# A change to a kernel

A Trainium2 kernel in raw Bass. Each change is traced through the code before it is run; then its result is given, and at the end why.

## The inputs

From the reference program:

~~~python
D_MODEL = 1024
BATCH = 1
SEQ = 256
DEPTH = 1
DEC_BATCH = 8
DEC_SEQ = 16
PAST_LEN = 512
CHUNK = 64
D_CONV_A = D_MODEL
D_CONV_B = D_MODEL
K_A = 3
K_B = 31
N_GROUPS = 4
EXPERTS_PER_GROUP = 8
N_EXPERTS = N_GROUPS * EXPERTS_PER_GROUP
TOP_K_IN_GROUP = 2
D_EXPERT = D_MODEL // 2
RMS_EPS = 1e-6
LN_EPS = 1e-5
SPLITS = (D_CONV_A, 2 * D_CONV_A, 3 * D_CONV_A, 3 * D_CONV_A + D_CONV_B, 3 * D_CONV_A + 2 * D_CONV_B)
IN_COLS = 3 * D_CONV_A + 2 * D_CONV_B + 2 * D_MODEL
kernel_name = "hybrid_shortconv_conformer_hmoe_stream_step"
_drawn_inputs = setup_inputs
def setup_inputs(seed: int = 0) -> dict:
    key = jax.random.key(seed)
    ks = jax.random.split(key, 32)
    f32 = jnp.float32
    nrm = lambda k, shape, s: jax.random.normal(k, shape, f32) * s
    L = DEPTH
    return {
        "x_prompt": nrm(ks[0], (BATCH, SEQ, D_MODEL), 1.0),
        "x_sample": nrm(ks[1], (DEC_BATCH, DEC_SEQ, D_MODEL), 1.0),
        "cache_conv_a": nrm(ks[2], (L, DEC_BATCH, K_A - 1, D_CONV_A), 1.0),
        "cache_conv_b": nrm(ks[3], (L, DEC_BATCH, K_B - 1, D_CONV_B), 1.0),
        "norm1_g": 1.0 + nrm(ks[4], (L, D_MODEL), 0.02),
        "w_in": nrm(ks[5], (L, D_MODEL, IN_COLS), D_MODEL ** -0.5),
        "gate_b": nrm(ks[6], (L, 2 * D_MODEL), 0.02),
        "conv_a_w": nrm(ks[7], (L, K_A, D_CONV_A), K_A ** -0.5),
        "w_out_a": nrm(ks[8], (L, D_CONV_A, D_MODEL), D_CONV_A ** -0.5),
        "conv_b_w": nrm(ks[9], (L, K_B, D_CONV_B), K_B ** -0.5),
        "conv_b_b": nrm(ks[10], (L, D_CONV_B), 0.02),
        "ln_b_g": 1.0 + nrm(ks[11], (L, D_CONV_B), 0.02),
        "ln_b_b": nrm(ks[12], (L, D_CONV_B), 0.02),
        "w_out_b": nrm(ks[13], (L, D_CONV_B, D_MODEL), D_CONV_B ** -0.5),
        "b_out_b": nrm(ks[14], (L, D_MODEL), 0.02),
        "w_o": nrm(ks[15], (L, D_MODEL, D_MODEL), D_MODEL ** -0.5),
        "norm2_g": 1.0 + nrm(ks[16], (L, D_MODEL), 0.02),
        "router_group_w": nrm(ks[17], (L, D_MODEL, N_GROUPS), D_MODEL ** -0.5),
        "router_group_b": nrm(ks[18], (L, N_GROUPS), 0.01),
        "router_expert_w": nrm(ks[19], (L, D_MODEL, N_EXPERTS), D_MODEL ** -0.5),
        "router_expert_b": nrm(ks[20], (L, N_EXPERTS), 0.01),
        "exp_w_gate": nrm(ks[21], (L, N_EXPERTS, D_MODEL, D_EXPERT), D_MODEL ** -0.5),
        "exp_w_up": nrm(ks[22], (L, N_EXPERTS, D_MODEL, D_EXPERT), D_MODEL ** -0.5),
        "exp_w_down": nrm(ks[23], (L, N_EXPERTS, D_EXPERT, D_MODEL), D_EXPERT ** -0.5),
        "final_norm_g": 1.0 + nrm(ks[24], (D_MODEL,), 0.02),
    }
def setup_inputs(seed=0):
    import zlib
    import numpy as np
    out = dict(_drawn_inputs(seed))
    spreads = {}
    factors = {'gate_b': 4.36,
     'ln_b_g': 10.735,
     'ln_b_b': 4.188,
     'b_out_b': 3.543,
     'router_group_b': 14.795,
     'router_expert_b': 11.376,
     'final_norm_g': 8.146,
     'norm2_g': 2.94}
    for name, (base, spread) in spreads.items():
        noise = np.random.default_rng([zlib.crc32(name.encode()), seed]).standard_normal(out[name].shape)
        drawn = base * np.exp(spread * noise) if base else spread * noise
        out[name] = __import__('jax').numpy.asarray(drawn.astype(out[name].dtype))
    for name, factor in factors.items():
        out[name] = (out[name] * factor).astype(out[name].dtype)
    return out
~~~

## The kernel

This version passes the check below. Parts that the changes do not touch are left out, as marked.

~~~python
from contextlib import ExitStack
import concourse.bass as bass
from concourse import mybir
F32 = mybir.dt.float32
F32R = mybir.dt.float32r
I32 = mybir.dt.int32
U32 = mybir.dt.uint32
BF16 = mybir.dt.bfloat16
ALU = mybir.AluOpType
ACT = mybir.ActivationFunctionType
AX = mybir.AxisListType
P = 128
def trunk_program(nc, x_prompt, x_sample, cache_a, cache_b, norm1_g, w_in, gate_b, conv_a_w, w_out_a, conv_b_w,
                  conv_b_b, ln_b_g, ln_b_b, w_out_b, b_out_b, w_o, norm2_g, group_w, group_b, expert_w, expert_b,
                  w_gate, w_up, w_down, final_g, y_prompt, y_sample, new_a_prompt, new_a_sample, new_b_prompt,
                  new_b_sample):
    D = x_prompt.shape[2]
    NP = x_prompt.shape[1]
    NS, TS = x_sample.shape[0], x_sample.shape[1]
    N = NP + NS * TS
    NT = N // P
    KB = D // P
    KA_TAPS, KB_TAPS = conv_a_w.shape[1], conv_b_w.shape[1]
    HA, HB = KA_TAPS - 1, KB_TAPS - 1
    NE, DE = w_gate.shape[1], w_gate.shape[3]
    NG = group_w.shape[2]
    EPG = NE // NG
    HK = DE // P
    T = 64
    HALF = 512
    RING = 6
    MAX_ITEMS = NE + 2 * N // T
    R = NG + NE
    BIG = 1.0e30
    PA = HA + NP
    SA = HA + TS
    PB, SB = HB + NP, HB + TS
    WA, WB = PA + NS * SA, PB + NS * SB
    SECTION = {"B": 0, "C": 1, "H": 2, "GA": 3, "GB": 4, "gA": 5, "gB": 6}
    CHUNKS = [("GB", 0), ("GA", 0), ("GB", 1), ("GA", 1), ("C", 0), ("H", 0), ("C", 1), ("H", 1), ("B", 0),
              ("B", 1), ("Wa", 0), ("Wa", 1), ("gA", 0), ("gA", 1), ("gB", 0), ("gB", 1), ("Wb", 0), ("Wb", 1),
              ("Wo", 0), ("Wo", 1)]
    NCH = len(CHUNKS)
    GROUPS = []
# ... lines 45 to 47 left out
    UNITS = 2 * NCH
    UK = KB // 2
    NW = 3
    BY_ACT = ("GB", "C", "Wa", "gA", "gB")
    CHUNK_END = [1 + max(i for i, x in enumerate(GROUPS) if x[2] == q) for q in range(NCH)]
    NBANK = 4
    def group(s, m):
        return [i for i, x in enumerate(GROUPS) if x[0] == s and x[1] == m][0]
    AUX = [("vec", 0, "dve")]
# ... lines 57 to 59 left out
    OUT_TILES = ["ap", "as", "bp", "bs0", "bs1"]
    AUX += [("new", j, "act") for j in range(2 * len(OUT_TILES))]
    AUX += [("mean", 0, "dve"), ("var", 0, "dve")]
    AUX += [("x2T", k, "act" if k % 2 else "dve") for k in range(KB)]
    AUX += [("logit", 0, "dve"), ("pos", 0, "dve"), ("table", 0, "dve")]
    HEAD = 7
    PRODUCTS = {q: [] for q in range(NCH)}
    head = [("b", m, tap) for tap in range(1, HEAD) for m in range(KB // 2, KB)]
    for q, n in ((4, 8), (5, 8), (7, 8)):
# ... lines 69 to 73 left out
    NPS = 4
    SLICES = {2: 4, 3: 5, 4: 4, 5: 5, 6: 4, 7: 5, 8: 4, 9: 5, 10: 5, 11: 5, 12: 5, 13: 4}
    MEAN_AT, VAR_AT, NEW_AT = 13, 14, 9
    def aux(name, j=0):
        return AUX.index([a for a in AUX if a[0] == name and a[1] == j][0])
    V_N1, V_GATE, V_CA, V_CB = 0, 1, 3, 3 + KA_TAPS
    V_CBB = V_CB + KB_TAPS
    V_LNG, V_LNB, V_BO = V_CBB + 1, V_CBB + 2, V_CBB + 3
    NV = V_BO + 1
    y_rows = nc.dram_tensor("expert_rows", (MAX_ITEMS * T, D), F32, kind="Internal").ap()
    with ExitStack() as ctx:
        def sb(name, shape, dt=F32):
            return ctx.enter_context(nc.sbuf_tensor(name, shape, dt))
        def sem(name):
            return ctx.enter_context(nc.semaphore(name))
        bank = [ctx.enter_context(nc.psum_tensor(f"bank{i}", [P, 512], F32)) for i in range(8)]
# ... lines 90 to 92 left out
        same = sb("same", [P, 4 * KB * N])
        def at(name, shape, dt, offset):
            return nc.alloc_sbuf_tensor_at(name, shape, dt, offset=offset)
        UNIT = 4 * UK * HALF
        ACTS = 4 * KB * N
# ... lines 98 to 105 left out
        x2T = at("x2T", [P, KB, N], F32, same_at)
        cva = at("cva", [P, KB, N], F32, same_at + ACTS)
# ... lines 108 to 110 left out
        n_tok = at("n_tok", [P, NT, D], F32, same_at + 3 * ACTS)
        merged = at("merged", [P, KB, N], F32, same_at + 3 * ACTS)
        merged_lo = at("merged_lo", [P, KB, N], F32R, same_at + 3 * ACTS)
        x_tok = sb("x_tok", [P, NT, D])
# ... lines 115 to 122 left out
        ident = sb("ident", [P, P])
        ones = sb("ones", [P, P])
        before = sb("before", [P, P])
        iota = sb("iota", [P, T])
        small = sb("small", [P, 48])
        rbias = sb("rbias", [P, R])[:, :]
        down_rank = sb("down_rank", [P, NE])[:, :]
        table = sb("table", [1, 2 * NE + 1], I32)
        ua_k = ua[:, :].rearrange("p (k n) -> p k n", k=KB)
        ub_k = ub[:, :].rearrange("p (k n) -> p k n", k=KB)
        def ua_new(m, tap):
            s = ua_k[:, m, PA:WA].rearrange("p (s n) -> p s n", s=NS)
            return ua_k[:, m, tap:tap + NP], s[:, :, tap:tap + TS]
        def ub_new(m, tap):
            s = ub_k[:, m, PB:WB].rearrange("p (s n) -> p s n", s=NS)
            return ub_k[:, m, tap:tap + NP], s[:, :, tap:tap + TS]
        def both(t):
            return t[:, 0:NP], t[:, NP:N].rearrange("p (s n) -> p s n", s=NS)
# ... lines 141 to 151 left out
        hid = cvb[:, 5:7, :].rearrange("p k n -> p (k n)")[0:T, 0:DE]
        hidT = cvb[:, 7, 0:HK * T].rearrange("p (k t) -> p k t", k=HK)
        y_half = stage[:, 0, 0:HALF]
        rowsA = x2T[:, :, :].rearrange("p k n -> p (k n)").rearrange("p (i d) -> p i d", d=D)
        rowsB = cva[:, :, :].rearrange("p k n -> p (k n)").rearrange("p (i d) -> p i d", d=D)
        rt = tmp[:, :, :].rearrange("p k n -> p (k n)")
        cols = [0]
        def scratch(n, rows=P):
            a = rt[0:rows, cols[0]:cols[0] + n]
            cols[0] += n
            return a
# ... lines 163 to 182 left out
        consts = sem("consts")
        hist_zero = sem("hist_zero")
        ssq_ready = sem("ssq_ready")
        root_in = sem("root_in")
        root_out = sem("root_out")
# ... lines 188 to 192 left out
        act_aux = sem("act_aux")
        dve_aux = sem("dve_aux")
# ... lines 195 to 207 left out
        tables_ready = sem("tables_ready")
# ... lines 209 to 215 left out
        hidT_ready = sem("hidT_ready")
        part_ready = [sem(f"part{i}_ready") for i in range(3)]
        rest_ready = sem("rest_ready")
        blank_zero = sem("blank_zero")
        sig_ready = sem("sig_ready")
        hid_ready = sem("hid_ready")
        down_done = sem("down_done")
        y_ready = sem("y_ready")
        y_stored = [sem(f"y_stored{i}") for i in range(2)]
        slots_ready = sem("slots_ready")
        all_stored = sem("all_stored")
        rows_in = [sem(f"rows_in{i}") for i in range(2 * NT)]
        final_ready = sem("final_ready")
        y_out = sem("y_out")
        def wait_group_read(eng, g):
            by_act = GROUPS[g][0] in BY_ACT
            n = sum((x[0] in BY_ACT) == by_act for x in GROUPS[:g + 1])
            eng.wait_ge(act_grp if by_act else dve_grp, n)
        def wait_aux_read(eng, a):
            n = sum(x[2] == AUX[a][2] for x in AUX[:a + 1])
            eng.wait_ge(act_aux if AUX[a][2] == "act" else dve_aux, n)
        def wait_unit_used(eng, u):
            if u % 2:
                eng.wait_ge(grp_done, CHUNK_END[u // 2])
            else:
                eng.wait_ge(half_done, u // 2 + 1)
        def product_number(kind, m, tap):
            order = [x for q in range(NCH) for x in PRODUCTS[q]]
            return order.index((kind, m, tap)) + 1
# ... lines 245 to 250 left out
        def wide(slot):
            return ring[slot][:, :].rearrange("p (k c) -> p k c", k=KB)
        def deep(slot):
            return ring[slot][:, :].rearrange("p (k c) -> p k c", k=HK)
# ... lines 255 to 265 left out
        coef = [scratch(NT) for _ in range(2)]
        psum_g = scratch(NT)
        slot_f = [scratch(NT) for _ in range(2)]
        slot_rem = scratch(2 * NT).rearrange("p (c i) -> p c i", c=2)
        slot_u32 = [scratch(NT).bitcast(U32) for _ in range(2)]
        cnt = scratch(1, NE)
        ntile = scratch(1, NE)
        ntile_b = scratch(P, NE)
# ... lines 274 to 276 left out
        OUT_ROWS = [HA, NS * HA, HB, NS // 2 * HB, NS // 2 * HB]
        nbs = new_b_sample.rearrange("l s h d -> (l s h) d")
        OUT_DST = [new_a_prompt.rearrange("l b h d -> (l b h) d"), new_a_sample.rearrange("l s h d -> (l s h) d"),
                   new_b_prompt.rearrange("l b h d -> (l b h) d"), nbs[0:NS // 2 * HB, :], nbs[NS // 2 * HB:, :]]
        PRODUCT_COUNT = sum(len(x) for x in PRODUCTS.values())
        CONV_B_OPS = KB * (2 * KB_TAPS - HEAD)
        ACT_AUX_NEW = sum(x[2] == "act" for x in AUX[:aux("mean")])
        WO_LAST = [[i for i, x in enumerate(GROUPS) if x == ("Wo", t, NCH - 1)][0] for t in range(NT)]
        XE = bank[0][:, 0:KB * T]
        G, U = bank[1][0:T, :], bank[1][T:2 * T, :]
        HT = bank[2][:, 0:HK * T]
        Y = bank[3]
        block = ctx.enter_context(nc.Block())
        @block.sync
        def _(sp):
            sp.dma_start(x_tok[:, 0:NP // P, :], x_prompt[0].rearrange("(i p) d -> p i d", p=P)).then_inc(x_in, 16)
            sp.dma_start(x_tok[:, NP // P, :], x_sample.rearrange("s t d -> (s t) d")).then_inc(x_in, 16)
            sp.wait_ge(vec_in, 16 * 8)
            for u in range(UNITS):
                (s, half), k0 = CHUNKS[u // 2], u % 2 * UK
                if u >= NW:
                    sp.wait_ge(lo_ready, u - NW + 1)
                w, c0 = (w_sq[s], half * HALF) if s in w_sq else (w_in_k, SECTION[s] * D + half * HALF)
                sp.dma_start(raw[u % NW][:, :, :], w[:, k0:k0 + UK, c0:c0 + HALF]).then_inc(unit_in[u % NW], 16)
            def expert_weights(e, par, first):
                for c in range(3):
                    slot = 3 * par + c
                    if first:
                        sp.wait_ge(lo_ready, UNITS)
                        if slot:
                            sp.wait_ge(grp_done, len(GROUPS))
                    else:
                        sp.wait_ge([gate_up_done, gate_up_done, down_done][c], last_item)
                    dst, src = (deep(slot), w_dn) if c == 2 else (wide(slot), w_gu[c])
                    sp.dma_start(dst, src[e, :, :, :] if first else
                                 src[bass.ds(e, 1), :, :, :].rearrange("e p k c -> p (e k) c"))\
                      .then_inc(weights_in[slot], 16)
            expert_weights(0, 0, True)
            expert_weights(1, 1, True)
            sp.wait_ge(tables_ready, 1)
            with sp.Fori(1, NE // 2) as pair:
                for par in range(2):
                    last_item = sp.value_load(table[0:1, bass.ds(pair * 2 + (NE + par - 1), 1)], min_val=1, max_val=MAX_ITEMS)
                    expert_weights(pair * 2 + par, par, False)
        @block.gpsimd
        def _(pool):
            pool.memset(ident[:], 0.0).then_inc(consts, 1)
            pool.memset(ones[:], 1.0).then_inc(consts, 1)
            pool.wait_ge(consts, 2)
            pool.affine_select(out=ident[:], in_=ident[:], pattern=[[1, P]], compare_op=ALU.not_equal, fill=1.0,
                               base=0, channel_multiplier=-1).then_inc(consts, 1)
            pool.affine_select(out=before[:], in_=ones[:], pattern=[[1, P]], compare_op=ALU.is_gt, fill=0.0,
                               base=0, channel_multiplier=-1).then_inc(consts, 1)
            pool.iota(iota[:], pattern=[[1, T]], base=0, channel_multiplier=0,
                      allow_small_or_imprecise_dtypes=True).then_inc(consts, 1)
# ... lines 332 to 335 left out
            def low_part(u):
                pool.wait_ge(hi_ready, u + 1)
                if u >= NW:
                    wait_unit_used(pool, u - NW)
                pool.tensor_tensor(w_lo[u % NW][:, :, :], raw[u % NW][:, :, :], w_hi[u % NW][:, :, :].bitcast(F32),
                                   ALU.subtract).then_inc(lo_ready, 1)
            low_part(0)
            low_part(1)
            for q, (s, half) in enumerate(CHUNKS):
# ... lines 345 to 360 left out
                            .then_inc(in_lo_ready, 1)
                if 2 * q + 3 < UNITS and not todo:
                    low_part(2 * q + 3)
                if q == 1:
                    wait_aux_read(pool, aux("xT", KB - 1))
                    pool.memset(n_tok[:, NT - 1, :], 0.0).then_inc(blank_zero, 1)
                    pool.wait_ge(blank_zero, 1)
                    for h in range(2):
                        pool.dma_start(
                            y_rows[NE * T:MAX_ITEMS * T, h * HALF:(h + 1) * HALF].rearrange("(a p) d -> p a d", p=P),
                            n_tok[:, NT - 1, 0:HALF].unsqueeze(1).to_broadcast([P, (MAX_ITEMS - NE) * T // P, HALF]))\
                            .then_inc(y_stored[h], 16)
                for m in range(4 * half, 4 * half + 4):
                    if s == "B":
                        pool.wait_ge(in_hi_ready, m + 1)
# ... lines 376 to 390 left out
                pool.wait_ge(part_ready[1], i + 1)
                pool.tensor_tensor(parts[2][:, i, :], n_tok[:, i, :], parts[1][:, i, :], ALU.subtract)\
                    .then_inc(part_ready[2], 1)
            pool.wait_ge(tables_ready, 1)
            for h in range(2):
                pool.wait_ge(y_stored[h], 16)
            items = pool.value_load(table[0:1, 2 * NE:2 * NE + 1], min_val=NE, max_val=MAX_ITEMS)
            with pool.Fori(0, items) as i:
                pool.wait_ge(y_ready, i + 1)
                for h in range(2):
                    pool.dma_start(y_rows[bass.ds(i * T, T), h * HALF:(h + 1) * HALF], y_half[h * T:(h + 1) * T, :])\
                        .then_inc(y_stored[h], 16)
            pool.wait_ge(slots_ready, 1)
            pool.wait_ge(all_stored, 1)
            for i in range(NT):
                for c in range(2):
                    pool.indirect_dma_start(
                        out=(rowsA if c == 0 else rowsB)[:, i, :], out_offset=None, in_=y_rows,
                        in_offset=bass.IndirectOffsetOnAxis(ap=slot_u32[c][:, i:i + 1], axis=0))\
                        .then_inc(rows_in[2 * i + c], 16)
        @block.scalar
        def _(act):
            rows = [(V_N1, norm1_g), (V_GATE, gate_b.rearrange("l (a d) -> (l a) d", d=D)),
# ... lines 414 to 423 left out
            def read_aux(a):
                name, j, eng = AUX[a]
                if eng != "act":
                    return
                b = bank[4 + a % 4]
                act.wait_ge(aux_done, a + 1)
                if name == "cb":
                    t, mh = j // 2, j % 2
                    for m in range(4):
                        dst = ub_k[:, 4 * mh + m, PB:WB].rearrange("p (s n) -> p s n", s=NS)[
                            :, 4 * t:4 * t + 4, 0:HB]
                        src = b[:, m * 4 * HB:(m + 1) * 4 * HB].rearrange("p (s n) -> p s n", s=4)
                        last = act.activation(dst, src, ACT.Copy)
                    last.then_inc(act_aux, 1)
                elif name == "new":
                    t, half = j // 2, j % 2
                    n = OUT_ROWS[t]
                    if t < 2 and half == 0:
                        wait_aux_read(act, aux("ca"))
                    if t >= 2 and half == 0:
                        act.wait_ge(stage_out[t % 2], 16 * (t // 2))
                    act.activation(stage[0:n, t % 2, half * 512:(half + 1) * 512], b[0:n, :], ACT.Copy)\
                       .then_inc(act_aux, 1)
                    if half == 1:
                        wait_aux_read(act, a)
                        act.dma_start(OUT_DST[t], stage[0:n, t % 2, :]).then_inc(stage_out[t % 2], 16)
                elif name == "x2T":
                    act.activation(x2T[:, j, :], b[:, 0:N], ACT.Copy).then_inc(act_aux, 1)
            def high_part(u):
                act.wait_ge(unit_in[u % NW], 16 * (u // NW + 1))
                if u >= NW:
                    wait_unit_used(act, u - NW)
                act.activation(w_hi[u % NW][:, :, :], raw[u % NW][:, :, :], ACT.Copy).then_inc(hi_ready, 1)
# ... lines 457 to 469 left out
            def form_product(kind, m, tap):
                n = product_number(kind, m, tap)
                if n > NPS:
                    act.wait_ge(product_added, n - NPS)
                src, v = (ua_new, V_CA) if kind == "a" else (ub_new, V_CB)
                for x, y in zip(src(m, tap), both(product[:, (n - 1) % NPS, :])):
                    last = act.activation(y, x, ACT.Copy, scale=vec[:, m, v + tap:v + tap + 1])
                last.then_inc(product_ready, 1)
            def high_in(m, src):
                act.activation(in_hi[:, m, :], src, ACT.Copy).then_inc(in_hi_ready, 1)
            for q, (s, half) in enumerate(CHUNKS):
# ... lines 481 to 525 left out
                for g in [i for i, x in enumerate(GROUPS) if x[2] == q]:
# ... lines 527 to 537 left out
                    elif s == "Wa":
                        if m == 0:
                            act.wait_ge(aux_done, aux("mean"))
                            for h in range(2):
                                act.wait_ge(y_stored[h], 16)
                        act.activation(merged[:, m, :], b, ACT.Copy).then_inc(act_grp, 1)
                    elif s == "gA":
                        if m < 4:
# ... lines 546 to 589 left out
            for i in range(NT):
                act.wait_ge(rest_ready, i + 1)
                act.activation(parts[1][:, i, :], n_tok[:, i, :], ACT.Copy).then_inc(part_ready[1], 1)
            act.wait_ge(tables_ready, 1)
            items = act.value_load(table[0:1, 2 * NE:2 * NE + 1], min_val=NE, max_val=MAX_ITEMS)
            xe_f = xe.rearrange("p k t -> p (k t)")
            act.wait_ge(gathered, 1)
            act.activation(xe_f, XE, ACT.Copy).then_inc(xe_ready, 1)
            with act.Fori(0, items) as i:
# ... lines 599 to 602 left out
                act.wait_ge(gathered, i + 2)
                act.activation(xe_f, XE, ACT.Copy).then_inc(xe_ready, 1)
            for i in range(NT):
                act.wait_ge(final_ready, i + 1)
                if i:
                    act.wait_ge(ssq_ready, 2 * NT + i)
                act.activation(junk, x_tok[:, i, :], ACT.Square, accum_out=small[:, 16 + i:17 + i]).then_inc(ssq_ready, 1)
            act.wait_ge(root_in, 4)
            act.activation(small[:, 24:24 + NT], small[:, 20:20 + NT], ACT.Sqrt).then_inc(root_out, 1)
            for i in range(NT):
                act.wait_ge(normed, 2 * NT + i + 1)
                dst = y_prompt[0, i * P:(i + 1) * P, :] if i < NP // P else y_sample.rearrange("s t d -> (s t) d")
# ... lines 615 to 619 left out
        def _(dve):
            chain = [0]
            def link(ins):
                chain[0] += 1
                ins.then_inc(dve_chain, 1)
                dve.wait_ge(dve_chain, chain[0])
            def rms_scale(n_ssq, n_root, src, mid, root, inv):
                dve.wait_ge(ssq_ready, n_ssq)
                dve.tensor_scalar(mid, src, 1.0 / D, 1e-6, ALU.mult, ALU.add).then_inc(root_in, 1)
                dve.wait_ge(root_out, n_root)
                link(dve.reciprocal(inv, root))
# ... lines 631 to 634 left out
            def read_aux(a):
                name, j, eng = AUX[a]
                if eng != "dve":
                    return
                b = bank[4 + a % 4]
                dve.wait_ge(aux_done, a + 1)
                if name == "vec":
                    dve.tensor_copy(vec[:, :, :].rearrange("p k v -> p (k v)"), b[:, 0:KB * NV]).then_inc(dve_aux, 1)
                elif name == "xT":
                    dve.wait_ge(dve_aux, 1)
                    dve.wait_ge(x_hi_ready, j + 1)
                    dve.scalar_tensor_tensor(x_lo[:, j, :], b[:, 0:N], vec[:, j, V_N1:V_N1 + 1],
                                             x_hi[:, j, :].bitcast(F32), ALU.mult, ALU.subtract).then_inc(dve_aux, 1)
                elif name == "ca":
                    for m in range(KB):
                        dst = ua_k[:, m, PA:WA].rearrange("p (s n) -> p s n", s=NS)[:, :, 0:HA]
                        src = b[:, m * NS * HA:(m + 1) * NS * HA].rearrange("p (s n) -> p s n", s=NS)
                        last = dve.tensor_copy(dst, src)
                    last.then_inc(dve_aux, 1)
                elif name == "x2T":
                    dve.tensor_copy(x2T[:, j, :], b[:, 0:N]).then_inc(dve_aux, 1)
# ... lines 656 to 755 left out
            def spread(col, n):
                return col.unsqueeze(2).to_broadcast([P, NT, n])
            def first_max(values, n, best, hot_out, ta):
                link(dve.tensor_reduce(best, values, AX.X, ALU.max))
                link(dve.tensor_tensor(ta, values, spread(best, n), ALU.is_equal))
                link(dve.tensor_tensor(ta, ta, down_rank[:, 0:n].unsqueeze(1).to_broadcast([P, NT, n]), ALU.mult))
                link(dve.tensor_reduce(psum_g, ta, AX.X, ALU.max))
                link(dve.tensor_tensor(hot_out, ta, spread(psum_g, n), ALU.is_equal))
            dve.wait_ge(consts, 6)
            first_max(lg[:, :, 0:NG], NG, gmax, ghot, t0[:, :, 0:NG])
            link(dve.tensor_tensor(gexp, lg[:, :, 0:NG], spread(gmax, NG), ALU.subtract))
            gpen = t1[:, :, 0:NG]
# ... lines 768 to 783 left out
            link(dve.tensor_tensor(coef[1], coef[1], psum_g, ALU.mult))
            link(dve.reciprocal(coef[0], coef[1]))
            link(dve.tensor_tensor(coef[1], dexp, coef[0], ALU.mult))
            a = aux("pos")
            b = bank[4 + a % 4]
            dve.wait_ge(aux_done, a + 1)
            link(dve.tensor_copy(cnt, b[0:NE, NT * NE:NT * NE + 1]))
# ... lines 791 to 802 left out
            for c in range(2):
                link(dve.tensor_tensor(t1, t0, hot[c], ALU.mult))
                link(dve.tensor_reduce(slot_f[c], t1, AX.X, ALU.add))
                link(dve.tensor_copy(slot_rem[:, c, :], slot_f[c]))
                link(dve.tensor_copy(slot_u32[c], slot_f[c]))
            dve.tensor_copy(small[:, 44:45], small[:, 12:13]).then_inc(slots_ready, 1)
            def pick_tokens():
                for i in range(NT):
                    dve.tensor_scalar(pick[:, i, :], iota[:, :], slot_rem[:, 0, i:i + 1], None, ALU.is_equal)\
                       .then_inc(pick_half, 1)
                for i in range(NT):
                    dve.wait_ge(pick_half, pick_base + i + 1)
                    last = dve.scalar_tensor_tensor(pick[:, i, :], iota[:, :], slot_rem[:, 1, i:i + 1],
                                                    pick[:, i, :], ALU.is_equal, ALU.add)
                last.then_inc(picked, 1)
                dve.wait_ge(picked, pick_n + 1)
                dve.tensor_scalar(slot_rem, slot_rem, -float(T), None, ALU.add).then_inc(rem_ready, 1)
                dve.wait_ge(rem_ready, pick_n + 1)
            dve.wait_ge(tables_ready, 1)
            dve.wait_ge(stage_out[0], 48)
            items = dve.value_load(table[0:1, 2 * NE:2 * NE + 1], min_val=NE, max_val=MAX_ITEMS)
            pick_base, pick_n = 0, 0
            pick_tokens()
            dve.wait_ge(gathered, 1)
            pick_base, pick_n = NT, 1
            pick_tokens()
            with dve.Fori(0, items) as i:
                dve.wait_ge(sig_ready, i + 1)
                dve.tensor_tensor(hid, U, sig, ALU.mult).then_inc(hid_ready, 1)
                dve.wait_ge(gathered, i + 2)
                pick_base, pick_n = NT * i + 2 * NT, i + 2
                pick_tokens()
                dve.wait_ge(down_done, i + 1)
                for h in range(2):
                    dve.wait_ge(y_stored[h], 16 * i + 16)
                dve.tensor_copy(y_half, Y[:, :]).then_inc(y_ready, 1)
            for h in range(2):
                dve.wait_ge(y_stored[h], 16 * items + 16)
            dve.tensor_copy(small[:, 45:46], small[:, 12:13]).then_inc(all_stored, 1)
            for i in range(NT):
                for c in range(2):
                    dve.wait_ge(rows_in[2 * i + c], 16)
                    rows = (rowsA if c == 0 else rowsB)[:, i, :]
                    ins = dve.scalar_tensor_tensor(x_tok[:, i, :], rows, coef[c][:, i:i + 1], x_tok[:, i, :],
                                                   ALU.mult, ALU.add)
                    if c == 0:
                        link(ins)
                    else:
                        ins.then_inc(final_ready, 1)
            rms_scale(3 * NT, 4, small[:, 16:16 + NT], small[:, 20:20 + NT], small[:, 24:24 + NT], small[:, 28:28 + NT])
            for i in range(NT):
                dve.scalar_tensor_tensor(n_tok[:, i, :], x_tok[:, i, :], small[:, 28 + i:29 + i], gf,
                                         ALU.mult, ALU.mult).then_inc(normed, 1)
        @block.tensor
        def _(pe):
            def start_aux(a):
                if a >= 4:
                    wait_aux_read(pe, a - 4)
                return bank[4 + a % 4]
            def end_aux(ins):
                ins.then_inc(aux_done, 1)
            pe.wait_ge(consts, 6)
            pe.wait_ge(vec_in, 16 * 8)
            b = start_aux(aux("vec"))
            for m in range(KB):
# ... lines 868 to 890 left out
            def new_rows(t, m):
                if t == 0:
                    return ua_k[:, m, PA - HA:PA]
                if t == 1:
                    return tails[:, m, 0:NS * HA]
                if t == 2:
                    return ub_k[:, m, PB - HB:PB]
                n = NS // 2 * HB
                return tails[:, m, NS * HA + (t - 3) * n:NS * HA + (t - 2) * n]
            def split_products(b, cols, w, x, k, first, last_of_group, weights_move):
                for n, (wp, xp) in enumerate(((w[0], x[0]), (w[0], x[1]), (w[1], x[0]))):
                    start, stop = first and n == 0, last_of_group and n == 2
                    if weights_move:
                        ins = pe.matmul(b, xp[:, k, cols], wp[:, k % UK, :], start=start, stop=stop)
                    else:
                        ins = pe.matmul(b, wp[:, k % UK, cols], xp[:, k, :], start=start, stop=stop)
                return ins
# ... lines 908 to 987 left out
            def gather(blocks):
                for k in blocks:
                    for c in range(3):
                        for i in range(NT):
                            last = pe.matmul(XE[:, k * T:(k + 1) * T], parts[c][:, i, k * P:(k + 1) * P],
                                             pick[:, i, :], start=(c == 0 and i == 0), stop=(c == 2 and i == NT - 1))
                if KB - 1 in blocks:
                    last.then_inc(gathered, 1)
            pe.wait_ge(picked, 1)
            for part in part_ready:
                pe.wait_ge(part, NT)
            wait_group_read(pe, len(GROUPS) - 1)
            gather(range(KB))
            def item(i, slots, filled):
                pe.wait_ge(xe_ready, i + 1)
                pe.wait_ge(weights_in[slots[0]], filled[0])
                pe.wait_ge(weights_in[slots[1]], filled[1])
                for k in range(KB):
                    for dst, slot in ((G, slots[0]), (U, slots[1])):
                        last = pe.matmul(dst, xe[:, k, :], wide(slot)[:, k, :], start=(k == 0), stop=(k == KB - 1))
                last.then_inc(gate_up_done, 1)
                pe.wait_ge(picked, i + 2)
                gather(range(KB // 2 - 1))
                pe.wait_ge(hid_ready, i + 1)
                gather([KB // 2 - 1])
                for k in range(HK):
                    last = pe.transpose(HT[:, k * T:(k + 1) * T], hid[:, k * P:(k + 1) * P], ident[0:T, 0:T])
                last.then_inc(hid_turned, 1)
                gather(range(KB // 2, KB))
                pe.wait_ge(hidT_ready, i + 1)
                pe.wait_ge(weights_in[slots[2]], filled[2])
                for k in range(HK):
                    for h in range(2):
                        last = pe.matmul(Y[h * T:(h + 1) * T, :], hidT[:, k, :],
                                         deep(slots[2])[:, k, h * HALF:(h + 1) * HALF],
                                         start=(k == 0), stop=(k == HK - 1))
                last.then_inc(down_done, 1)
# ... lines 1025 to 1031 left out
                    filled = [pair * 16 + 16] * 3
                    with pe.Fori(0, n) as j:
                        item(first + j, slots, filled)
_INS = ["x_prompt", "x_sample", "cache_conv_a", "cache_conv_b", "norm1_g", "w_in", "gate_b", "conv_a_w", "w_out_a",
        "conv_b_w", "conv_b_b", "ln_b_g", "ln_b_b", "w_out_b", "b_out_b", "w_o", "norm2_g", "router_group_w",
        "router_group_b", "router_expert_w", "router_expert_b", "exp_w_gate", "exp_w_up", "exp_w_down",
        "final_norm_g"]
def kernel(**inputs):
# ... lines 1040 to 1044 left out
    for name in _INS:
        a = np.ascontiguousarray(inputs[name])
        arrays[f"in_{name}"] = a
        args.append(nc.dram_tensor(f"in_{name}", a.shape, mybir.dt.from_np(a.dtype), kind="ExternalInput").ap())
    xp, xs, ca, cb = (inputs[n].shape for n in _INS[:4])
    outs = [xp, xs, (ca[0], xp[0]) + tuple(ca[2:]), ca, (cb[0], xp[0]) + tuple(cb[2:]), cb]
    for i, shape in enumerate(outs):
        args.append(nc.dram_tensor(f"out_{i}", tuple(shape), F32, kind="ExternalOutput").ap())
# ... lines 1053 to 1056 left out
~~~

## The check

Each version is built for the chip and then run in the instruction-level simulator with its race detector on. The run must end, and the outputs must be finite and agree with the reference within bounds. A version can fail by a data race, a semaphore race, a deadlock, NaN or inf, wrong values, a read of memory that it has not written, or a refusal by the build. The simulator fills memory that was never written with NaN and refuses most reads of bytes that still belong to an earlier tile. The race detector takes semaphore waits and drains, with what follows from them, as order. Queue order serves between TensorE's matmuls and transposes, except in the row-tile case below; on another engine it does not order a compute instruction's write after an earlier compute instruction's read, whatever the distance. It also counts as data races, when nothing orders them, two engines on one PSUM bank and 32-partition quadrant, reads included; two matmuls from different row tiles of one tiling mode into one bank and quadrant; and two Pool instructions in which different Q7 cores both read or both write the same 16 partitions, the cores being counted from each operand's start partition. A wait on an engine's compute instruction covers its earlier compute instructions. Most reads of SBUF or PSUM bytes last written under another tensor's name are refused, padding included.

## Change 1, to the kernel above

~~~diff
--- before.py
+++ after.py
@@ -62,6 +62,7 @@
     AUX += [("mean", 0, "dve"), ("var", 0, "dve")]
     AUX += [("x2T", k, "act" if k % 2 else "dve") for k in range(KB)]
     AUX += [("logit", 0, "dve"), ("pos", 0, "dve"), ("table", 0, "dve")]
+    AUX += [("spread", j, "act") for j in range(4)]
     HEAD = 7
     PRODUCTS = {q: [] for q in range(NCH)}
     head = [("b", m, tap) for tap in range(1, HEAD) for m in range(KB // 2, KB)]
@@ -80,7 +81,6 @@
     V_CBB = V_CB + KB_TAPS
     V_LNG, V_LNB, V_BO = V_CBB + 1, V_CBB + 2, V_CBB + 3
     NV = V_BO + 1
-    y_rows = nc.dram_tensor("expert_rows", (MAX_ITEMS * T, D), F32, kind="Internal").ap()
     with ExitStack() as ctx:
         def sb(name, shape, dt=F32):
             return ctx.enter_context(nc.sbuf_tensor(name, shape, dt))
@@ -125,6 +125,7 @@
         before = sb("before", [P, P])
         iota = sb("iota", [P, T])
         small = sb("small", [P, 48])
+        own_slot = small[:, 47:48]
         rbias = sb("rbias", [P, R])[:, :]
         down_rank = sb("down_rank", [P, NE])[:, :]
         table = sb("table", [1, 2 * NE + 1], I32)
@@ -152,8 +153,10 @@
         hid = cvb[:, 5:7, :].rearrange("p k n -> p (k n)")[0:T, 0:DE]
         hidT = cvb[:, 7, 0:HK * T].rearrange("p (k t) -> p k t", k=HK)
         y_half = stage[:, 0, 0:HALF]
-        rowsA = x2T[:, :, :].rearrange("p k n -> p (k n)").rearrange("p (i d) -> p i d", d=D)
-        rowsB = cva[:, :, :].rearrange("p k n -> p (k n)").rearrange("p (i d) -> p i d", d=D)
+        diagonal = x2T[:, 0:4, :]
+        spread_rows = x2T[:, 4:8, :]
+        spread_back = cva[:, 4, :]
+        spread_part = cva[:, 5:7, :]
         rt = tmp[:, :, :].rearrange("p k n -> p (k n)")
         cols = [0]
         def scratch(n, rows=P):
@@ -216,16 +219,18 @@
         hidT_ready = sem("hidT_ready")
         part_ready = [sem(f"part{i}_ready") for i in range(3)]
         rest_ready = sem("rest_ready")
-        blank_zero = sem("blank_zero")
         sig_ready = sem("sig_ready")
         hid_ready = sem("hid_ready")
         down_done = sem("down_done")
         y_ready = sem("y_ready")
-        y_stored = [sem(f"y_stored{i}") for i in range(2)]
         slots_ready = sem("slots_ready")
-        all_stored = sem("all_stored")
-        rows_in = [sem(f"rows_in{i}") for i in range(2 * NT)]
-        final_ready = sem("final_ready")
+        coefs_ready = sem("coefs_ready")
+        diagonal_ready = sem("diagonal_ready")
+        own_slot_ready = sem("own_slot_ready")
+        back_part = sem("back_part")
+        back_ready = sem("back_ready")
+        combined = sem("combined")
+        tile_added = sem("tile_added")
         y_out = sem("y_out")
         def wait_group_read(eng, g):
             by_act = GROUPS[g][0] in BY_ACT
@@ -267,7 +272,6 @@
         psum_g = scratch(NT)
         slot_f = [scratch(NT) for _ in range(2)]
         slot_rem = scratch(2 * NT).rearrange("p (c i) -> p c i", c=2)
-        slot_u32 = [scratch(NT).bitcast(U32) for _ in range(2)]
         cnt = scratch(1, NE)
         ntile = scratch(1, NE)
         ntile_b = scratch(P, NE)
@@ -286,6 +290,8 @@
         G, U = bank[1][0:T, :], bank[1][T:2 * T, :]
         HT = bank[2][:, 0:HK * T]
         Y = bank[3]
+        def back(t):
+            return bank[4 + 2 * (t % 2)], bank[5 + 2 * (t % 2)]
         block = ctx.enter_context(nc.Block())
         @block.sync
         def _(sp):
@@ -323,6 +329,8 @@
             pool.memset(ident[:], 0.0).then_inc(consts, 1)
             pool.memset(ones[:], 1.0).then_inc(consts, 1)
             pool.wait_ge(consts, 2)
+            pool.iota(own_slot, pattern=[[0, 1]], base=0, channel_multiplier=1,
+                      allow_small_or_imprecise_dtypes=True).then_inc(consts, 1)
             pool.affine_select(out=ident[:], in_=ident[:], pattern=[[1, P]], compare_op=ALU.not_equal, fill=1.0,
                                base=0, channel_multiplier=-1).then_inc(consts, 1)
             pool.affine_select(out=before[:], in_=ones[:], pattern=[[1, P]], compare_op=ALU.is_gt, fill=0.0,
@@ -361,15 +369,6 @@
                             .then_inc(in_lo_ready, 1)
                 if 2 * q + 3 < UNITS and not todo:
                     low_part(2 * q + 3)
-                if q == 1:
-                    wait_aux_read(pool, aux("xT", KB - 1))
-                    pool.memset(n_tok[:, NT - 1, :], 0.0).then_inc(blank_zero, 1)
-                    pool.wait_ge(blank_zero, 1)
-                    for h in range(2):
-                        pool.dma_start(
-                            y_rows[NE * T:MAX_ITEMS * T, h * HALF:(h + 1) * HALF].rearrange("(a p) d -> p a d", p=P),
-                            n_tok[:, NT - 1, 0:HALF].unsqueeze(1).to_broadcast([P, (MAX_ITEMS - NE) * T // P, HALF]))\
-                            .then_inc(y_stored[h], 16)
                 for m in range(4 * half, 4 * half + 4):
                     if s == "B":
                         pool.wait_ge(in_hi_ready, m + 1)
@@ -391,23 +390,6 @@
                 pool.wait_ge(part_ready[1], i + 1)
                 pool.tensor_tensor(parts[2][:, i, :], n_tok[:, i, :], parts[1][:, i, :], ALU.subtract)\
                     .then_inc(part_ready[2], 1)
-            pool.wait_ge(tables_ready, 1)
-            for h in range(2):
-                pool.wait_ge(y_stored[h], 16)
-            items = pool.value_load(table[0:1, 2 * NE:2 * NE + 1], min_val=NE, max_val=MAX_ITEMS)
-            with pool.Fori(0, items) as i:
-                pool.wait_ge(y_ready, i + 1)
-                for h in range(2):
-                    pool.dma_start(y_rows[bass.ds(i * T, T), h * HALF:(h + 1) * HALF], y_half[h * T:(h + 1) * T, :])\
-                        .then_inc(y_stored[h], 16)
-            pool.wait_ge(slots_ready, 1)
-            pool.wait_ge(all_stored, 1)
-            for i in range(NT):
-                for c in range(2):
-                    pool.indirect_dma_start(
-                        out=(rowsA if c == 0 else rowsB)[:, i, :], out_offset=None, in_=y_rows,
-                        in_offset=bass.IndirectOffsetOnAxis(ap=slot_u32[c][:, i:i + 1], axis=0))\
-                        .then_inc(rows_in[2 * i + c], 16)
         @block.scalar
         def _(act):
             rows = [(V_N1, norm1_g), (V_GATE, gate_b.rearrange("l (a d) -> (l a) d", d=D)),
@@ -449,6 +431,8 @@
                         act.dma_start(OUT_DST[t], stage[0:n, t % 2, :]).then_inc(stage_out[t % 2], 16)
                 elif name == "x2T":
                     act.activation(x2T[:, j, :], b[:, 0:N], ACT.Copy).then_inc(act_aux, 1)
+                elif name == "spread":
+                    act.activation(spread_rows[:, j, :], b[:, 0:N], ACT.Copy).then_inc(act_aux, 1)
             def high_part(u):
                 act.wait_ge(unit_in[u % NW], 16 * (u // NW + 1))
                 if u >= NW:
@@ -538,8 +522,6 @@
                     elif s == "Wa":
                         if m == 0:
                             act.wait_ge(aux_done, aux("mean"))
-                            for h in range(2):
-                                act.wait_ge(y_stored[h], 16)
                         act.activation(merged[:, m, :], b, ACT.Copy).then_inc(act_grp, 1)
                     elif s == "gA":
                         if m < 4:
@@ -590,6 +572,18 @@
             for i in range(NT):
                 act.wait_ge(rest_ready, i + 1)
                 act.activation(parts[1][:, i, :], n_tok[:, i, :], ACT.Copy).then_inc(part_ready[1], 1)
+            def put_on_diagonals(j, column):
+                for i in range(NT):
+                    act.activation(diagonal[:, j, i * P:(i + 1) * P], ident[:, :], ACT.Copy, scale=column[:, i:i + 1])\
+                       .then_inc(diagonal_ready, 1)
+            act.wait_ge(coefs_ready, 1)
+            for c in range(2):
+                put_on_diagonals(c, coef[c])
+            act.wait_ge(slots_ready, 1)
+            for c in range(2):
+                put_on_diagonals(2 + c, slot_f[c])
+            for j in range(4):
+                read_aux(aux("spread", j))
             act.wait_ge(tables_ready, 1)
             items = act.value_load(table[0:1, 2 * NE:2 * NE + 1], min_val=NE, max_val=MAX_ITEMS)
             xe_f = xe.rearrange("p k t -> p (k t)")
@@ -603,12 +597,12 @@
                 act.wait_ge(gathered, i + 2)
                 act.activation(xe_f, XE, ACT.Copy).then_inc(xe_ready, 1)
             for i in range(NT):
-                act.wait_ge(final_ready, i + 1)
+                act.wait_ge(tile_added, items * NT + (NT + i + 1))
                 if i:
                     act.wait_ge(ssq_ready, 2 * NT + i)
                 act.activation(junk, x_tok[:, i, :], ACT.Square, accum_out=small[:, 16 + i:17 + i]).then_inc(ssq_ready, 1)
-            act.wait_ge(root_in, 4)
-            act.activation(small[:, 24:24 + NT], small[:, 20:20 + NT], ACT.Sqrt).then_inc(root_out, 1)
+                act.wait_ge(root_in, 4 + i)
+                act.activation(small[:, 24 + i:25 + i], small[:, 20 + i:21 + i], ACT.Sqrt).then_inc(root_out, 1)
             for i in range(NT):
                 act.wait_ge(normed, 2 * NT + i + 1)
                 dst = y_prompt[0, i * P:(i + 1) * P, :] if i < NP // P else y_sample.rearrange("s t d -> (s t) d")
@@ -761,7 +755,7 @@
                 link(dve.tensor_tensor(ta, ta, down_rank[:, 0:n].unsqueeze(1).to_broadcast([P, NT, n]), ALU.mult))
                 link(dve.tensor_reduce(psum_g, ta, AX.X, ALU.max))
                 link(dve.tensor_tensor(hot_out, ta, spread(psum_g, n), ALU.is_equal))
-            dve.wait_ge(consts, 6)
+            dve.wait_ge(consts, 7)
             first_max(lg[:, :, 0:NG], NG, gmax, ghot, t0[:, :, 0:NG])
             link(dve.tensor_tensor(gexp, lg[:, :, 0:NG], spread(gmax, NG), ALU.subtract))
             gpen = t1[:, :, 0:NG]
@@ -784,6 +778,7 @@
             link(dve.tensor_tensor(coef[1], coef[1], psum_g, ALU.mult))
             link(dve.reciprocal(coef[0], coef[1]))
             link(dve.tensor_tensor(coef[1], dexp, coef[0], ALU.mult))
+            dve.tensor_copy(small[:, 45:46], small[:, 12:13]).then_inc(coefs_ready, 1)
             a = aux("pos")
             b = bank[4 + a % 4]
             dve.wait_ge(aux_done, a + 1)
@@ -804,8 +799,8 @@
                 link(dve.tensor_tensor(t1, t0, hot[c], ALU.mult))
                 link(dve.tensor_reduce(slot_f[c], t1, AX.X, ALU.add))
                 link(dve.tensor_copy(slot_rem[:, c, :], slot_f[c]))
-                link(dve.tensor_copy(slot_u32[c], slot_f[c]))
             dve.tensor_copy(small[:, 44:45], small[:, 12:13]).then_inc(slots_ready, 1)
+            dve.tensor_copy(small[:, 46:47], small[:, 12:13]).then_inc(dve_aux, 1)
             def pick_tokens():
                 for i in range(NT):
                     dve.tensor_scalar(pick[:, i, :], iota[:, :], slot_rem[:, 0, i:i + 1], None, ALU.is_equal)\
@@ -818,8 +813,22 @@
                 dve.wait_ge(picked, pick_n + 1)
                 dve.tensor_scalar(slot_rem, slot_rem, -float(T), None, ALU.add).then_inc(rem_ready, 1)
                 dve.wait_ge(rem_ready, pick_n + 1)
+            def add_rows(i):
+                for t in range(NT):
+                    dve.wait_ge(combined, i * NT + t + 1)
+                    dve.wait_ge(tile_added, i * NT + t + 1)
+                    for h in range(2):
+                        xs = x_tok[:, t, h * HALF:(h + 1) * HALF]
+                        last = dve.tensor_tensor(xs, back(t)[h][:, :], xs, ALU.add)
+                    last.then_inc(tile_added, 1)
             dve.wait_ge(tables_ready, 1)
             dve.wait_ge(stage_out[0], 48)
+            dve.memset(y_half, 0.0).then_inc(y_ready, 1)
+            dve.memset(spread_back, 0.0).then_inc(back_ready, 1)
+            dve.tensor_copy(small[:, 39:40], small[:, 12:13]).then_inc(tile_added, NT)
+            wait_aux_read(dve, aux("spread", 3))
+            upper = own_slot[T:2 * T, :]
+            dve.tensor_scalar(upper, upper, -float(T), None, ALU.add).then_inc(own_slot_ready, 1)
             items = dve.value_load(table[0:1, 2 * NE:2 * NE + 1], min_val=NE, max_val=MAX_ITEMS)
             pick_base, pick_n = 0, 0
             pick_tokens()
@@ -829,28 +838,28 @@
             with dve.Fori(0, items) as i:
                 dve.wait_ge(sig_ready, i + 1)
                 dve.tensor_tensor(hid, U, sig, ALU.mult).then_inc(hid_ready, 1)
+                add_rows(i)
                 dve.wait_ge(gathered, i + 2)
                 pick_base, pick_n = NT * i + 2 * NT, i + 2
                 pick_tokens()
+                for c in range(2):
+                    dve.wait_ge(own_slot_ready, i + 1)
+                    dve.scalar_tensor_tensor(spread_part[:, c, :], spread_rows[:, 2 + c, :], own_slot,
+                                             spread_rows[:, c, :], ALU.is_equal, ALU.mult).then_inc(back_part, 1)
+                dve.wait_ge(back_part, i * 2 + 2)
+                dve.tensor_scalar(own_slot, own_slot, float(T), None, ALU.add).then_inc(own_slot_ready, 1)
+                dve.tensor_tensor(spread_back, spread_part[:, 0, :], spread_part[:, 1, :], ALU.add)\
+                   .then_inc(back_ready, 1)
                 dve.wait_ge(down_done, i + 1)
-                for h in range(2):
-                    dve.wait_ge(y_stored[h], 16 * i + 16)
+                dve.wait_ge(combined, i * NT + NT)
                 dve.tensor_copy(y_half, Y[:, :]).then_inc(y_ready, 1)
-            for h in range(2):
-                dve.wait_ge(y_stored[h], 16 * items + 16)
-            dve.tensor_copy(small[:, 45:46], small[:, 12:13]).then_inc(all_stored, 1)
-            for i in range(NT):
-                for c in range(2):
-                    dve.wait_ge(rows_in[2 * i + c], 16)
-                    rows = (rowsA if c == 0 else rowsB)[:, i, :]
-                    ins = dve.scalar_tensor_tensor(x_tok[:, i, :], rows, coef[c][:, i:i + 1], x_tok[:, i, :],
-                                                   ALU.mult, ALU.add)
-                    if c == 0:
-                        link(ins)
-                    else:
-                        ins.then_inc(final_ready, 1)
-            rms_scale(3 * NT, 4, small[:, 16:16 + NT], small[:, 20:20 + NT], small[:, 24:24 + NT], small[:, 28:28 + NT])
-            for i in range(NT):
+            add_rows(items)
+            for i in range(NT):
+                dve.wait_ge(ssq_ready, 2 * NT + i + 1)
+                dve.tensor_scalar(small[:, 20 + i:21 + i], small[:, 16 + i:17 + i], 1.0 / D, 1e-6, ALU.mult, ALU.add)\
+                   .then_inc(root_in, 1)
+                dve.wait_ge(root_out, 4 + i)
+                link(dve.reciprocal(small[:, 28 + i:29 + i], small[:, 24 + i:25 + i]))
                 dve.scalar_tensor_tensor(n_tok[:, i, :], x_tok[:, i, :], small[:, 28 + i:29 + i], gf,
                                          ALU.mult, ALU.mult).then_inc(normed, 1)
         @block.tensor
@@ -861,7 +870,7 @@
                 return bank[4 + a % 4]
             def end_aux(ins):
                 ins.then_inc(aux_done, 1)
-            pe.wait_ge(consts, 6)
+            pe.wait_ge(consts, 7)
             pe.wait_ge(vec_in, 16 * 8)
             b = start_aux(aux("vec"))
             for m in range(KB):
@@ -993,11 +1002,22 @@
                                              pick[:, i, :], start=(c == 0 and i == 0), stop=(c == 2 and i == NT - 1))
                 if KB - 1 in blocks:
                     last.then_inc(gathered, 1)
+            for j in range(4):
+                pe.wait_ge(diagonal_ready, (j + 1) * NT)
+                b = start_aux(aux("spread", j))
+                end_aux(pe.matmul(b[:, 0:N], ones[:, :], diagonal[:, j, :], start=True, stop=True))
             pe.wait_ge(picked, 1)
             for part in part_ready:
                 pe.wait_ge(part, NT)
             wait_group_read(pe, len(GROUPS) - 1)
             gather(range(KB))
+            def combine(t, i):
+                pe.wait_ge(tile_added, i * NT + (NT, NT - 1, NT + 1)[t])
+                for h, b in enumerate(back(t)):
+                    of_half = slice(h * T, (h + 1) * T)
+                    last = pe.matmul(b[:, :], spread_back[of_half, t * P:(t + 1) * P], y_half[of_half, :],
+                                     start=True, stop=True)
+                last.then_inc(combined, 1)
             def item(i, slots, filled):
                 pe.wait_ge(xe_ready, i + 1)
                 pe.wait_ge(weights_in[slots[0]], filled[0])
@@ -1006,13 +1026,18 @@
                     for dst, slot in ((G, slots[0]), (U, slots[1])):
                         last = pe.matmul(dst, xe[:, k, :], wide(slot)[:, k, :], start=(k == 0), stop=(k == KB - 1))
                 last.then_inc(gate_up_done, 1)
+                pe.wait_ge(y_ready, i + 1)
+                pe.wait_ge(back_ready, i + 1)
+                combine(0, i)
+                combine(1, i)
                 pe.wait_ge(picked, i + 2)
-                gather(range(KB // 2 - 1))
                 pe.wait_ge(hid_ready, i + 1)
-                gather([KB // 2 - 1])
+                gather([0])
                 for k in range(HK):
                     last = pe.transpose(HT[:, k * T:(k + 1) * T], hid[:, k * P:(k + 1) * P], ident[0:T, 0:T])
                 last.then_inc(hid_turned, 1)
+                gather(range(1, KB // 2))
+                combine(2, i)
                 gather(range(KB // 2, KB))
                 pe.wait_ge(hidT_ready, i + 1)
                 pe.wait_ge(weights_in[slots[2]], filled[2])
@@ -1032,6 +1057,11 @@
                     filled = [pair * 16 + 16] * 3
                     with pe.Fori(0, n) as j:
                         item(first + j, slots, filled)
+            items = pe.value_load(table[0:1, 2 * NE:2 * NE + 1], min_val=NE, max_val=MAX_ITEMS)
+            pe.wait_ge(y_ready, items + 1)
+            pe.wait_ge(back_ready, items + 1)
+            for t in range(NT):
+                combine(t, items)
 _INS = ["x_prompt", "x_sample", "cache_conv_a", "cache_conv_b", "norm1_g", "w_in", "gate_b", "conv_a_w", "w_out_a",
         "conv_b_w", "conv_b_b", "ln_b_g", "ln_b_b", "w_out_b", "b_out_b", "w_o", "norm2_g", "router_group_w",
         "router_group_b", "router_expert_w", "router_expert_b", "exp_w_gate", "exp_w_up", "exp_w_down",
~~~

### Trace

Step 1. The hunks in order.
- AUX gains `("spread", j, "act")`, four entries in banks 4..7.
- `y_rows` goes. `own_slot = small[:, 47:48]` arrives.
- `rowsA` and `rowsB` go; `diagonal`, `spread_rows` lie in x2T and `spread_back`, `spread_part` in cva.
- Semaphores: blank_zero, y_stored, all_stored, rows_in, final_ready out; coefs_ready, diagonal_ready, own_slot_ready, back_part, back_ready, combined, tile_added in.
- `slot_u32` goes; `back(t)` names bank pairs 4/5 and 6/7.
- Pool: an iota into own_slot; the blank store, row stores and gathers removed.
- Act: spread reads, diagonals, a y_stored wait dropped, the tail made per tile.
- DVE: consts 7, coefs_ready, one more dve_aux, initial fills, `add_rows`, spread_back work, a per-tile tail.
- PE: consts 7, four spread matmuls, `combine`, a reordered `item`, a final combine.

Step 2. Shapes. N = 256+128 = 384, NT = 3, KB = 8, T = 64. x2T[:, 0:4] and [:, 4:8] hold four rows of 384 each. cva row 4 is 384 wide and rows 5:7 are two more. `y_half` is [128, 512], with partitions h*64.. holding half h of each output row.

Step 3. Consts. Printed increments were five and the waits said 6, so one lies in lines 332 to 335; with own_slot the total is 7, matching both changed waits. Would a hidden Pool wait at 5 now release before the iota? Those lines are left out, so no finding rests there.

Step 4. Is the order of the AUX reads sound? The preceding entries are x2T7, logit, pos, table. `start_aux` for spread 0..3 waits on those four. Spreads 1..3 need dve_aux for logit, pos and table. The change adds one increment, after slots_ready. The increments for logit and pos would be in left-out DVE lines, and the printed `link(dve.tensor_copy(cnt, ...))` increments dve_chain instead. The sum of three cannot be formed from print; this stays an open deadlock risk.

Step 5. Diagonals. Act waits coefs_ready, which follows the linked writes of coef[0] and coef[1]. It then reads `ident` and a [P,1] scale, both legal for ACTIVATE. Overwriting x2T is behind the router matmul, because coef derives from the logits. Values land at column i*128+p. `ones` times diagonal puts token n's value on every partition. PE waits diagonal_ready at 3, 6, 9, 12, which matches NT increments per j. slot_f has linked writes before slots_ready. Output width 384 fits one bank. The largest slot is below 44*64 = 2816, exact in fp32.

Step 6. Does the startup circle block? Act needs coefs_ready and slots_ready, both issued by DVE before its `wait_aux_read(dve, aux("spread", 3))`. PE needs only diagonals and the reads of Step 4. DVE then picks, and PE waits picked 1. Apart from Step 4's count, this moves.

Step 7. Could combine(0, 0) overwrite bank 4 while Act still reads a spread there? y_ready, back_ready and tile_added are raised before DVE waits for the spread reads, so they do not help. `pe.wait_ge(picked, 1)` comes before the first item, and DVE issued that pick after the act_aux wait. That line orders it.

Step 8. tile_added, starting at 3. In item i, combine(0) waits 3i+3, the previous tile 2's read of banks 4/5. combine(1) waits 3i+2, the previous tile 1's read of 6/7. combine(2) waits 3i+4, this item's tile 0. For i=0 the values are 3, 2, 4; for i=5 they are 18, 17, 19. add_rows waits 3i+t+1, the previous addition to the same x_tok tile. After the loop, tile i gives 3*items+3+i+1, Act's wait exactly. Only DVE increments it. The increment of NT on one compute instruction differs from the Trainium skill's overview, which speaks of compute increments of 1; that page does not show a refusal of 3.

Step 9. A cycle inside an item? PE: gate/up, combine 0 and 1 (y_ready i+1, from the previous trip), picked i+2 (two picks precede the loop), hid_ready, gather([0]), transposes, gather(1..3), combine 2, the remaining gather. DVE: hid first, then add_rows(i). Its tile 0 needs combined 3i+1, already issued, and yields 3i+4 for combine 2. Its tile 2 needs 3i+3, which does not depend on anything later on DVE. Then gathered i+2 and down_done i+1. The last trip behaves alike, and `pe.wait_ge(y_ready, items + 1)` receives 1+items. No cycle.

Step 10. own_slot. Iota gives 0..127 and the upper half loses 64, so both halves hold 0..63. Trip i compares slots with 64*i+p. The addition waits back_part 2i+2 before overwriting and raises own_slot_ready to i+2; the next trip waits that. The start partition 64 is aligned with itself.

Step 11. A DVE write after a DVE read of spread_part? Trip i writes parts that trip i-1's addition read. add_rows(i) waited combined 3i+1, and PE had waited back_ready i+1, which that addition raised. The order follows across engines. spread_back's rewrite comes after combined 3i+3. y_half's rewrite has `combined, i * NT + NT` as well.

Step 12. PSUM. The matmuls of one combine use row tiles 0..63 and 64..127 but different banks of the pair. Tiles 0 and 2 reuse each bank with the same row tile. The PSUM page's row-tile collision is therefore avoided, and each matmul has start=True. DVE takes only one PSUM input in add_rows. Banks 0..3 keep their users.

Step 13. Values. At i=0, zeros times zeros add nothing, with both buffers memset after `stage_out[0], 48`. Trip i+1 adds item i, and the tail adds the last. Each token is multiplied by its coefficient once per chosen slot. Unused slots have zero coefficients and finite rows.

Step 14. The tail. Three root rounds came before, so root_in 4, 5, 6 and root_out 4, 5, 6 fit. Act raises ssq_ready 7, 8, 9, DVE's waits. The reciprocal is linked before its use. `junk` is now written while combine(1, items) may read y_half and spread_back; its definition is left out, so an overlap cannot be decided. n_tok's old readers precede gathered.

Step 15. Removed parts. Act's dropped y_stored wait guarded a DMA read of n_tok that no longer exists; `aux_done` still guards the transposes. Pool's dropped wait on xT also vanishes; the later printed Pool work waits in_hi_ready itself. Whether xe, sig or pick share cva rows 4..6 is in left-out lines.

Step 16. Weighing. No printed line yields a fault. Open are the dve_aux total, first met if wrong, a hidden consts wait, and the aliases of junk and cva. The riskiest new access is PE writing bank 4 in combine while earlier readers remain; `pe.wait_ge(picked, 1)` closes it for Act's spread reads, and `pe.wait_ge(tile_added, i * NT + (NT, NT - 1, NT + 1)[t])` for the reads in add_rows. The forecast is a pass, with deadlock at the spread entries as the chief alternative.

Verdict before the run: it passes the check (chance of passing: 71 in 100).

### Result

The version passed the check.

## Why change 1 passed

A near version failed with a data race:

~~~text
RaceCondition: Serialization hazard (Pool instruction with Q7 core 4 writing SBUF partitions 64-79 then Pool instruction with Q7 core 0 writing SBUF partitions 64-79): the earlier instruction is Pool instruction #6 and engine Pool is only synchronized with Pool instructions through #4 when the current instruction issues; two Q7 cores both reading, or both writing, the same 16 SBUF partitions at the same time can corrupt data and hang the Pool engine (seen on trn2 hardware). Make the Pool engine wait for the earlier instruction's completion before it issues the current one.
Earlier instruction:
[cut]
~~~

From that version to this one (the hunks that bear on the fault; 8 others are left out):

~~~diff
--- before.py
+++ after.py
@@ -330,8 +329,7 @@
             pool.memset(ident[:], 0.0).then_inc(consts, 1)
             pool.memset(ones[:], 1.0).then_inc(consts, 1)
-            for h in range(2):
-                pool.iota(own_slot[h * T:(h + 1) * T, :], pattern=[[0, 1]], base=0, channel_multiplier=1,
-                          allow_small_or_imprecise_dtypes=True).then_inc(consts, 1)
-            pool.wait_ge(consts, 4)
+            pool.wait_ge(consts, 2)
+            pool.iota(own_slot, pattern=[[0, 1]], base=0, channel_multiplier=1,
+                      allow_small_or_imprecise_dtypes=True).then_inc(consts, 1)
             pool.affine_select(out=ident[:], in_=ident[:], pattern=[[1, P]], compare_op=ALU.not_equal, fill=1.0,
                                base=0, channel_multiplier=-1).then_inc(consts, 1)
@@ -758,5 +756,5 @@
                 link(dve.tensor_reduce(psum_g, ta, AX.X, ALU.max))
                 link(dve.tensor_tensor(hot_out, ta, spread(psum_g, n), ALU.is_equal))
-            dve.wait_ge(consts, 8)
+            dve.wait_ge(consts, 7)
             first_max(lg[:, :, 0:NG], NG, gmax, ghot, t0[:, :, 0:NG])
             link(dve.tensor_tensor(gexp, lg[:, :, 0:NG], spread(gmax, NG), ALU.subtract))
@@ -822,12 +821,13 @@
                         xs = x_tok[:, t, h * HALF:(h + 1) * HALF]
                         last = dve.tensor_tensor(xs, back(t)[h][:, :], xs, ALU.add)
-                    last.then_inc(final_ready if last_rows else tile_added, 1)
+                    last.then_inc(tile_added, 1)
             dve.wait_ge(tables_ready, 1)
             dve.wait_ge(stage_out[0], 48)
             dve.memset(y_half, 0.0).then_inc(y_ready, 1)
             dve.memset(spread_back, 0.0).then_inc(back_ready, 1)
-            dve.tensor_copy(small[:, 46:47], small[:, 12:13]).then_inc(tile_added, NT)
-            wait_aux_read(dve, aux("spread", 1))
-            dve.tensor_copy(small[:, 46:47], small[:, 12:13]).then_inc(own_slot_ready, 1)
+            dve.tensor_copy(small[:, 39:40], small[:, 12:13]).then_inc(tile_added, NT)
+            wait_aux_read(dve, aux("spread", 3))
+            upper = own_slot[T:2 * T, :]
+            dve.tensor_scalar(upper, upper, -float(T), None, ALU.add).then_inc(own_slot_ready, 1)
             items = dve.value_load(table[0:1, 2 * NE:2 * NE + 1], min_val=NE, max_val=MAX_ITEMS)
             pick_base, pick_n = 0, 0
@@ -871,5 +871,5 @@
             def end_aux(ins):
                 ins.then_inc(aux_done, 1)
-            pe.wait_ge(consts, 8)
+            pe.wait_ge(consts, 7)
             pe.wait_ge(vec_in, 16 * 8)
             b = start_aux(aux("vec"))
~~~

The place closest to a fault is how `own_slot` gets 0..63 in both halves. The near version issued two Pool iotas, the second on `own_slot[h * T:(h + 1) * T, :]` with h = 1. Q7 cores are counted from the operand's start partition, so core 0 writes partitions 64-79 there. In a full-height operand starting at 0, core 4 writes them. The message names exactly that pair, core 4 then core 0, with Pool synchronized only through #4 while #6 is the earlier one. #6 is likely `pool.memset(ones[:], 1.0)`, because the wait, `pool.wait_ge(consts, 4)`, came after the iotas.

The rule is in the check text and the message: two Pool instructions whose different cores both write the same 16 partitions need a wait between them, even for different tensors.

The passing version writes `pool.iota(own_slot, ...)` over all 128 partitions, so core k keeps the same partitions as in the memsets and `affine_select`s. The half-height step moved to DVE: `dve.tensor_scalar(upper, upper, -float(T), None, ALU.add)`, ordered after the iota by `dve.wait_ge(consts, 7)`. That operand starts at 64, but DVE has no Q7 cores. The iota also follows `pool.wait_ge(consts, 2)`; whether that placement alone would have cured the split form is not run.

The trace in hindsight. The pass was argued mainly by steps 7 to 12, whose counts recompute: at i = 5 combine waits 18, 17 and 19. The deciding risk was not tested: steps 3 and 10 took the new iota as a count and a range of values, without asking which Q7 core writes which partitions. The result settles for this check the doubts that rested on left-out lines: the `dve_aux` total of step 4, a hidden consts wait in step 3, `junk` in step 14, and the aliases of cva rows 4..6 in step 15. Step 8's increment of NT on one DVE instruction is accepted by the simulator; its behaviour on the chip is not run.

To carry over. When a change adds a Pool compute instruction, count the Q7 cores from each operand's start partition and compare them with neighbouring Pool instructions not separated by a wait, even where the tensors differ.
